# A change to a kernel

A Trainium2 kernel in Tile. Each change is traced through the code before it is run; then its result is given, and at the end why.

## The inputs

From the reference program:

~~~python
D_MODEL = 1024
BATCH = 1
SEQ = 2048
DEPTH = 2
GRID_W = 64
CTX_LEN = 256
D_MIX = D_MODEL
N_GROUPS = 4
GROUP_W = D_MIX // N_GROUPS
HEAD_DIM = 64
NORM_EPS = 1e-6
ROPE_BASE = 10000.0
NEG_INF = -1e30
CONV_W = 4
LRU_BLOCKS = GROUP_W // HEAD_DIM
LRU_BLOCK = GROUP_W // LRU_BLOCKS
LRU_C = 8.0
GDN_HEADS = GROUP_W // HEAD_DIM
GDN_CHUNK = 64
GDN_INV_STEPS = GDN_CHUNK.bit_length() - 2
RET_HEADS = GROUP_W // HEAD_DIM
RET_CHUNK = 64
SWA_HEADS = GROUP_W // HEAD_DIM
SWA_KV_HEADS = 2
SWA_GROUP = SWA_HEADS // SWA_KV_HEADS
SWA_KV_W = SWA_KV_HEADS * HEAD_DIM
WINDOW = 128
SWA_BLOCK = WINDOW
IN_SPLITS = (
    ('lru_x', GROUP_W), ('lru_z', GROUP_W),
    ('gdn_qkv', 3 * GROUP_W), ('gdn_z', GROUP_W), ('gdn_alpha', 2 * GDN_HEADS), ('gdn_beta', 2 * GDN_HEADS),
    ('ret_q', GROUP_W), ('ret_k', GROUP_W), ('ret_v', GROUP_W), ('ret_z', GROUP_W),
    ('swa_q', GROUP_W), ('swa_k', SWA_KV_W), ('swa_v', SWA_KV_W), ('swa_z', GROUP_W),
)
~~~

The reference program's inputs, by name, type and shape:

~~~text
x: float32 [1, 2048, 1024]
c: float32 [1, 1024]
ctx: float32 [1, 256, 1024]
c_ctx: float32 [1024]
w_mod: float32 [2, 1024, 3072]
b_mod: float32 [2, 3072]
pre_norm_g: float32 [2, 1024]
post_norm_g: float32 [2, 1024]
w_in: float32 [2, 1024, 3344]
w_out: float32 [2, 1024, 1024]
lru_conv_w: float32 [2, 4, 256]
lru_conv_b: float32 [2, 256]
lru_w_r: float32 [2, 2, 4, 64, 64]
lru_b_r: float32 [2, 2, 256]
lru_w_i: float32 [2, 2, 4, 64, 64]
lru_b_i: float32 [2, 2, 256]
lru_lambda: float32 [2, 2, 256]
gdn_conv_w: float32 [2, 4, 768]
gdn_a_log: float32 [2, 2, 4]
gdn_dt_bias: float32 [2, 2, 4]
gdn_norm_g: float32 [2, 64]
ret_decay_logit: float32 [2, 2, 4]
swa_sink: float32 [2, 4]
~~~

## The kernel

This version passes the check below. Parts that the changes do not touch are left out, as marked.

~~~python
import concourse.bass as bass
import concourse.tile as tile
from concourse import mybir
F32 = mybir.dt.float32
F32R = mybir.dt.float32r
BF = mybir.dt.bfloat16
F16 = mybir.dt.float16
AF = mybir.ActivationFunctionType
ALU = mybir.AluOpType
AX = mybir.AxisListType
PSUM = bass.MemoryType.PSUM
DRAM = bass.MemoryType.DRAM
D = 1024
KT = 8
NT = 18
NB = 9
NTOK = 2304
# ... lines 18 to 20 left out
W_AB, W_AF, W_B, W_C = 0, 272, 1296, 2320
# ... lines 22 to 29 left out
R_W = 2140
ORDER_B = [1, 0] + list(range(17, 1, -1))
CORDER_B = [3, 2, 1, 0] + list(range(35, 3, -1))
# ... lines 33 to 39 stand in the diff
        self.x, self.ctx, self.cpk, self.w_mod = x, ctx, cpk, w_mod
        self.fpk, self.rpk, self.w_in, self.w_out, self.lru_w = fpk, rpk, w_in, w_out, lru_w
        self.consts, self.rope, self.out = consts, rope, out
# ... lines 43 to 54 stand in the diff
        tc = self.tc
        with tc.tile_pool(name="dram", bufs=1, space=DRAM) as self.dp, \
             tc.tile_pool(name="const", bufs=1) as self.cp, \
# ... lines 58 to 67 stand in the diff
    def weave(self, streams):
        now = 0.0
        live = [[g, 0.0, None] for g in streams]
        while live:
            pick = None
            for st in live:
                if st[2] is not None:
# ... lines 75 to 77 left out
                if st[1] <= now:
                    pick = st
                    break
            if pick is None:
                rest = [st[1] for st in live if st[2] is None]
                assert rest, "streams wait for each other"
# ... lines 84 to 111 left out
    def setup(self):
        nc, cp, dp = self.nc, self.cp, self.dp
        C = self.t(cp, [128, C_W], "C")
        nc.sync.dma_start(C, self.consts)
        self.C = C
        self.id = C[:, C_ID:C_ID + 128]
        self.bfid = self.t(cp, [128, 128], "bfid", BF)
        nc.vector.tensor_copy(self.bfid, self.id)
        self.bfm = self.t(cp, [128, 256], "bfm", BF)
        nc.vector.tensor_copy(self.bfm, C[:, C_ML:C_ML + 256])
        self.id16 = self.t(cp, [128, 128], "id16", F16)
        nc.vector.tensor_copy(self.id16, self.id)
        self.i16 = self.t(cp, [128, 64], "i16", F16)
        nc.vector.tensor_copy(self.i16, C[:, C_I64:C_I64 + 64])
        self.n16 = self.t(cp, [128, 64], "n16", F16)
# ... lines 127 to 134 left out
        self.x1 = self.t(dp, [NTOK, D], "x1")
        self.modd = self.t(dp, [DEPTH, 2, 3 * D], "modd")
# ... lines 137 to 148 left out
        self.law = self.t(dp, [NB, 128, 2, 2, 256], "lawd")
# ... lines 150 to 175 left out
    def mod_scale(self, mp):
        nc = self.nc
        cs = self.t(mp, [128, 16], "cs")
        nc.sync.dma_start(cs, self.cpk)
        th = self.t(mp, [128, 16], "cth")
        nc.scalar.activation(th, cs, AF.Tanh, scale=0.5)
        nc.vector.tensor_scalar(cs, cs, 0.5, None, op0=MULT)
        self.csil = self.t(self.lp, [128, 16], "csil")
        nc.vector.scalar_tensor_tensor(self.csil, th, 1.0, cs, op0=ADD, op1=MULT)
    def mod(self, l, part, mp, bufs):
        nc = self.nc
        n = 2 - part
        ps = self.sc()
        for kt in range(KT):
            wt = self.t(mp, [128, n * 1024], f"wmod{part}", bufs=bufs)
            nc.sync.dma_start(wt, self.w_mod[l, kt * 128:(kt + 1) * 128, part * 2048:part * 2048 + n * 1024])
            for j in range(2 * n):
                nc.tensor.matmul(ps[32 * j:32 * j + 2, :512], self.csil[:, 2 * kt:2 * kt + 2], wt[:, 512 * j:512 * j + 512],
                                 start=kt == 0, stop=kt == KT - 1, tile_position=(0, 32 * j))
            yield 0.9, 6
        row = self.t(mp, [128, 2, 256], "cth2").rearrange("p a n -> p (a n)")
        for j in range(2 * n):
            nc.vector.tensor_copy(row[32 * j:32 * j + 2], ps[32 * j:32 * j + 2, :512])
            nc.sync.dma_start(self.modd[l, :, part * 2048 + 512 * j:part * 2048 + 512 * j + 512], row[32 * j:32 * j + 2])
# ... lines 200 to 216 left out
    def norm_block(self, b, pool):
# ... lines 218 to 237 left out
        for k2 in range(KT // 2):
# ... lines 239 to 243 left out
            h = self.t(pool, [128, 2, 256], "nh", bufs=2)
# ... lines 245 to 262 left out
    def load_w(self, src, off, stage):
        nc = self.nc
        ws = [self.t(self.wp, [128, 2, 1024], "w", F32R, 8) for _ in range(KT)]
        n = 0
        for i in range(2):
            sl = slice(i * 512, i * 512 + 512)
            for kt, w in enumerate(ws):
                pool, tag, bufs = stage[n % len(stage)]
                n += 1
                raw = self.t(pool, [128, 512], tag, bufs=bufs)
                nc.sync.dma_start(raw, src[kt * 128:(kt + 1) * 128, off + i * 512:off + i * 512 + 512])
                nc.scalar.copy(w[:, 0, sl], raw)
                (nc.gpsimd if kt % 2 else nc.vector).tensor_tensor(w[:, 1, sl], raw, w[:, 0, sl].bitcast(F32), op=SUB)
        return ws
    def dense_tok(self, ps, hh, s, ws, c0, n):
        for kt in range(KT):
            sl = slice(s * 128, (s + 1) * 128)
            self.mm(ps, hh[:, 0, kt, sl], ws[kt][:, 0, c0:c0 + n], kt == 0, False)
            self.mm(ps, hh[:, 0, kt, sl], ws[kt][:, 1, c0:c0 + n], False, False)
            self.mm(ps, hh[:, 1, kt, sl], ws[kt][:, 0, c0:c0 + n], False, kt == KT - 1)
# ... lines 283 to 285 left out
    def dense_tok2(self, ps, hh, s, ws):
        sl = slice(s * 128, (s + 1) * 128)
        for kt in range(KT):
            for a, c in ((0, 0), (0, 1), (1, 0)):
                for k in range(2):
                    self.mm(ps[k], hh[:, a, kt, sl], ws[kt][:, c, 512 * k:512 * k + 512], kt == 0 and a + c == 0, kt == KT - 1 and a == 1)
            yield 1.3, 0
    def dense_feat(self, ps, hh, ws, c0):
        for kt in range(KT):
            sl = slice(c0, c0 + 128)
            self.mm(ps, ws[kt][:, 0, sl], hh[:, 0, kt], kt == 0, False)
            self.mm(ps, ws[kt][:, 1, sl], hh[:, 0, kt], False, False)
            self.mm(ps, ws[kt][:, 0, sl], hh[:, 1, kt], False, kt == KT - 1)
# ... lines 299 to 303 left out
        self.nc.vector.scalar_tensor_tensor(dst, tmp, 1.0, src, op0=ADD, op1=MULT)
    def layer(self, l):
        tc = self.tc
# ... lines 307 to 324 stand in the diff
        nc.sync.dma_start(raw, self.w_in[l, :, W_AB:W_AB + 272].rearrange("(k p) n -> p k n", p=128))
        nc.scalar.copy(wt[:, 0], raw)
        nc.vector.tensor_tensor(wt[:, 1], raw, wt[:, 0].bitcast(F32), op=SUB)
        wt = [wt[:, :, kt] for kt in range(KT)]
        wf = self.w
        cw = self.t(pa, [128, 6, 4], "gcw")
        nc.vector.tensor_scalar(cw.rearrange("p f k -> p (f k)"), self.f[:, F_GCW:F_GCW + 24], 0.5, None, op0=MULT)
        self.ab = self.t(self.lp, [128, NT, 16], "ab")
        self.lru_setup(pa)
        self.lprev = None
        self.hh, self.normed, self.dense = {}, -1, -1
        def norms():
            for b in range(NB):
                yield lambda b=b: self.dense >= b - 2
                yield from self.norm_block(b, pa)
        xbs = {}
        def dense():
            for b in range(NB):
                yield lambda b=b: self.normed >= b
                hh = self.hh[b]
                xb = self.t(pa, [128, 8, 272], "xb", bufs=2)
                xbs[b] = xb
                for f2 in range(4):
                    ps = self.pd() if f2 % 2 else self.pg()
                    p3 = ps.rearrange("p (i n) -> p i n", i=2)
                    for i in range(2):
                        f = 2 * f2 + i
                        yield from self.dense_feat(p3[:, i], hh, wf, f * 128)
                    nc.scalar.copy(xb[:, 2 * f2:2 * f2 + 2, 2:258], p3)
                if b <= 1:
                    nc.gpsimd.memset(xb[:, :, 0:2], 0.0)
                else:
                    nc.gpsimd.tensor_copy(xb[:, :, 0:2], xbs[b - 1][:, :, 256:258])
                    nc.gpsimd.tensor_copy(xbs[b - 1][:, :, 258:259], xb[:, :, 2:3])
                if b == 0 or b == NB - 1:
                    nc.gpsimd.memset(xb[:, :, 258:259], 0.0)
                self.dense = b
                for s in range(2):
                    t = 2 * b + s
                    ps = self.pd() if s else self.pg()
                    yield from self.dense_tok(ps[:, :272], hh, s, wt, 0, 272)
                    nc.scalar.copy(self.ab[:, t], ps[:, :16])
                    if t >= 2 or not self.last:
                        th = self.t(pa, [128, 256], "azt")
                        zz = self.t(pa, [128, 256], "azz", bufs=2)
                        self.silu2(zz, th, ps[:, 16:272])
                        nc.sync.dma_start(self.gz[t], zz)
            self.w = self.load_w(self.w_in[l], W_B, [(pa, "nx", 3)] * 3 + [(pa, "nj", 1)] + [(pa, "nh", 2)] * 2)
            with self.tc.high_priority(1000):
                self.gdn_gates(pa)
        def convs():
            for b in range(NB):
                need = b if b in (0, NB - 1) else b + 1
                yield lambda need=need: self.dense >= need
                self.conv_block(b, xbs[b], cw, pa)
                yield from self.lru_block(b, xbs[b], pa)
        self.weave([norms(), convs(), dense()])
    def conv_block(self, b, xb, cw, pa):
        nc = self.nc
        fl = lambda a: a.rearrange("p f n -> p (f n)")
        for f2 in range(3):
            z = self.t(pa, [128, 2, 256], "cz", bufs=2)
            for i in range(2):
                f = 2 * f2 + i
                nc.vector.tensor_scalar(z[:, i], xb[:, f, 0:256], cw[:, f, 0:1], None, op0=MULT)
                for j in range(1, 4):
                    nc.vector.scalar_tensor_tensor(z[:, i], xb[:, f, j:j + 256], cw[:, f, j:j + 1], z[:, i], op0=MULT, op1=ADD)
            th = self.t(pa, [128, 2, 256], "cth2")
            nc.scalar.activation(th, z, AF.Tanh)
            nc.vector.scalar_tensor_tensor(fl(z), fl(th), 1.0, fl(z), op0=ADD, op1=MULT)
            nc.sync.dma_start(self.hg[b, :, 2 * f2:2 * f2 + 2], z)
    def pass_b(self, pp):
# ... lines 397 to 406 stand in the diff
        self.gA = [[self.t(pp, [128, 8, 2, 64], f"gA{i}{j}", F16) for j in range(2)] for i in range(2)]
        self.gfree = list(self.gA)
        self.gYT = self.t(pp, [128, 8, 2, 64], "gYT", F16)
        for Z in self.gA[0] + self.gA[1] + [self.gYT]:
            nc.gpsimd.memset(Z, 0.0)
# ... lines 412 to 418 stand in the diff
                yield lambda i=i: self.taken >= i
                if i % 2 == 0:
                    hh = self.load_h(t // 2)
                if i == NT - 1:
                    pa_, pb_ = self.pd(), self.pd()
                    yield from self.dense_tok2((pa_, pb_), hh, t % 2, wb)
                else:
                    pa_ = self.pd()
                    yield from self.dense_tok(pa_, hh, t % 2, wb, 0, 512)
                    pb_ = self.pd()
                    yield from self.dense_tok(pb_, hh, t % 2, wb, 512, 512)
                rets.append((t, pa_, pb_))
            yield lambda: not self.busy[0]
            self.w = self.load_w(self.w_in[l], W_C, [(pp, tag, 1) for tag in ("law", "gh6", "ggcB", "gF", "gbm")])
        rets = []
        self.taken = 0
        def ret():
            for t in SEQ:
                yield lambda: len(rets) > 0
                steps = self.ret_tile(*rets.pop(0), pp)
                yield from (self.ahead(steps, 1500) if t in SEQ[:3] else steps)
# ... lines 440 to 447 left out
    def ret_setup(self, sp):
        nc, C = self.nc, self.C
# ... lines 450 to 454 left out
        self.rD = self.t(sp, [128, 2, 2, 128], "rD")
        tmp = self.t(sp, [128, 4, 64], "rota").rearrange("p (d a) e -> p d (a e)", d=2)
        for h in range(4):
# ... lines 458 to 460 left out
            nc.vector.tensor_tensor(self.rD[:, h % 2, h // 2], tmp[:, 0], tmp[:, 1], op=ADD)
# ... lines 462 to 471 left out
    def rotate(self, dst, src, n, cos, sin, pool):
        nc = self.nc
        a = self.t(pool, [128, 4, 64], "rota")
        nc.vector.tensor_tensor(a[:, :n], src.rearrange("p (h d) -> p h d", d=64), cos[:, None].to_broadcast([128, n, 64]), op=MULT)
        c = self.t(pool, [128, 4, 2, 32], "rotb")
# ... lines 477 to 479 left out
    def ret_tile(self, t, pa, pb, pp):
        nc = self.nc
        q_on = t >= 2 or not self.last
        qk = self.t(pp, [128, 512], "rqk")
        v = self.t(pp, [128, 256], "rv")
        nc.scalar.copy(v, pb[:, :256])
        if q_on:
            th = self.t(pp, [128, 4, 64], "rota").rearrange("p a b -> p (a b)")
# ... lines 488 to 516 left out
        pt = self.pm()
# ... lines 518 to 567 left out
    def ret_out(self, t, pp):
# ... lines 569 to 574 left out
        o0 = self.t(pp, [128, 256], "roo")
        nc.sync.dma_start(o0, self.Or[t])
        zz = self.t(pp, [128, 256], "roz")
        nc.sync.dma_start(zz, self.rz[t])
        po = self.pm()
        for h in range(4):
            self.mm(po[:, h * 64:(h + 1) * 64], q[:, h * 128:(h + 1) * 128], S[:, h * 64:(h + 1) * 64])
# ... lines 582 to 587 left out
        sq = self.t(pp, [128, 4, 64], "rosq")
# ... lines 589 to 595 left out
        pt = self.pm()
        for i in range(2):
            nc.tensor.transpose(pt[:, i * 128:(i + 1) * 128], o0[:, i * 128:(i + 1) * 128], self.id)
        y = self.t(pp, [128, 2, 128], "roy")
        nc.scalar.copy(y, pt[:, :256].rearrange("p (i n) -> p i n", i=2))
        nc.sync.dma_start(self.yT[t // 2, :, 4:6, s * 128:(s + 1) * 128], y)
        yield 0.22, 0
    def gdn_gates(self, sp):
        nc, C, lp = self.nc, self.C, self.lp
        f = lambda a: a.rearrange("p t u -> p (t u)")
        al = self.t(sp, [128, 18, 8], "gal")
        nc.vector.tensor_tensor(al, self.ab[:, :, 0:8], self.rb[:, None, 0:8].to_broadcast([128, NT, 8]), op=ADD)
        g = self.t(sp, [128, 18, 8], "gg")
        self.softplus(sp, f(g), f(al), 144, "g")
        ea = self.t(sp, [128, 8], "gea")
# ... lines 611 to 616 left out
        ps = self.sc()
        self.mm(ps[:, 0:144], C[:, C_TRIF:C_TRIF + 128], f(g))
        self.mm(ps[:, 144:288], C[:, C_TRIB:C_TRIB + 128], f(g))
        self.mm(ps[:, 288:432], C[:, C_BLK:C_BLK + 128], f(g))
# ... lines 621 to 632 left out
        for c in range(2):
            p2 = ps[:, 512 + 144 * c:656 + 144 * c]
            self.mm(p2, C[:, C_SEL + 128 * c:C_SEL + 128 * c + 128], f(g))
# ... lines 636 to 639 left out
        for lo, n in ((0, 16), (16, 2)):
            pt = pts[:, 32 * lo:32 * lo + 128]
            nc.tensor.transpose(pt[:8 * n, 0:128], f(gc)[:, 8 * lo:8 * (lo + n)], self.id)
            st = self.t(sp, [128, 128], "azz", bufs=2)
# ... lines 644 to 650 stand in the diff
        t8 = lambda tag, dt=F32, bufs=1: self.t(pp, [128, 8, 64], tag, dt, bufs)
        p8 = lambda ps: ps.rearrange("p (u e) -> p u e", e=64)
        yield lambda: not self.busy[0]
        self.busy[0] = 1
        h6 = self.t(pp, [128, 6, 128], "gh6")
        nc.sync.dma_start(h6, self.hg[t // 2, :, :, (t % 2) * 128:(t % 2) * 128 + 128])
        gcB = t8("ggcB")
# ... lines 658 to 665 left out
        sq = t8("gF")
        nc.scalar.activation(sq.rearrange("p u e -> p (u e)"), ptk, AF.Square)
        rs = self.t(pp, [128, 8], "grs", bufs=2)
# ... lines 669 to 677 stand in the diff
        b2 = lambda a: a[:, None].to_broadcast([128, 2, 4, 64])
        sc = lambda a: a[:, t].rearrange("p (d h) -> p d h", d=2)[:, :, :, None].to_broadcast([128, 2, 4, 64])
        ms = lambda m: m[:, :, None].to_broadcast([128, 2, 4, 64])
        d4 = lambda a: a.rearrange("p (d h) i -> p d h i", d=2)
        pt = self.pm()
        for i in range(4):
            nc.tensor.transpose(pt[:, i * 128:(i + 1) * 128], qk[:, i * 128:(i + 1) * 128], self.id)
        qkT = self.t(pp, [128, 512], "gqkT")
        nc.scalar.copy(qkT, pt)
        yield 0.44, 0.8
        F = t8("gF")
        nc.gpsimd.tensor_tensor(F, gcB, self.gc[:, t, :, None].to_broadcast([128, 8, 64]), op=SUB)
        nc.vector.scalar_tensor_tensor(F, F, -1.0, F, op0=MULT, op1=MINO)
        nc.scalar.activation(F, F, AF.Exp)
        bm = t8("gbm")
        nc.gpsimd.tensor_tensor(d4(bm), ms(self.mST), sc(self.bt), op=MULT)
# ... lines 694 to 700 stand in the diff
                r = slice(64 * par, 64 * par + 64)
                for c in range(2):
                    cs = slice(64 * c, 64 * c + 64)
                    kk = qkT[r, 256 + hp * 128 + 64 * c:256 + hp * 128 + 64 * c + 64]
                    self.mm(pg[cs, par, hp * 64:hp * 64 + 64], kk, kk)
                    if out_on:
                        self.mm(pg[cs, par, 128 + hp * 64:128 + hp * 64 + 64], kk, qkT[r, hp * 128 + 64 * c:hp * 128 + 64 * c + 64])
        for par in range(2):
            hv = lambda a: a.rearrange("p (d hp par) i -> p d hp par i", d=2, par=2)[:, :, :, par]
            gsrc = lambda o: pg[:, par, o:o + 128].rearrange("p (hp i) -> p hp i", i=64)[:, None].to_broadcast([128, 2, 2, 64])
            nc.vector.tensor_tensor(hv(F), gsrc(0), hv(F), op=MULT)
            if out_on:
                ka = KA[:, :, :, 1].rearrange("p d (hp par) i -> p d hp par i", par=2)[:, :, :, par]
                nc.vector.tensor_tensor(ka, gsrc(128), hv(FI), op=MULT)
        T = bm
        nc.gpsimd.tensor_tensor(T, bm, F, op=MULT)
# ... lines 717 to 726 left out
        diag(lambda r, c: nc.scalar.copy(Ah[r, :, c], T[r]))
# ... lines 728 to 732 left out
        YT = self.gYT
        diag(lambda r, c: nc.vector.tensor_tensor(YT[r, :, c], Ah[r, :, c], lev(0)[r], op=MULT))
        Y = t8("gY", F16)
        diag(lambda r, c: nc.vector.transpose(Y[r], YT[r, :, c]))
        yield 0, 1.5
        for k in range(1, 6):
            p1 = p8(self.pg())
            for u in range(8):
                self.mm(p1[:, u], st(Ah, u), Y[:, u])
            M = t8("gM", F16)
# ... lines 743 to 745 left out
            for u in range(8):
                self.mm(p2[:, u], st(YT, u), M[:, u])
            if k == 5:
                p3 = p8(self.pg())
                for u in range(8):
                    diag(lambda r, c: self.mm(p3[r, u], M[r, u], YT[r, u, c]))
            Y = t8("gY", F16)
            nc.scalar.copy(Y, p2)
            if k == 5:
                diag(lambda r, c: nc.scalar.copy(YT[r, :, c], p3[r]))
# ... lines 756 to 761 left out
        for u in range(8):
            for A in (Ah, Al):
                self.mm(pr[:, u], st(A, u), Y[:, u], False, u == 7 and A is Al)
        self.gfree.append(slot)
        Rh = t8("gRh", F16)
        nc.scalar.mul(Rh, pr, -1024.0)
        Rl = t8("gRl", F16)
# ... lines 769 to 810 left out
        for x in range(2):
            pm = self.pm().rearrange("p (h n) -> p h n", h=4)
            pc = self.pm()[:, :256].rearrange("p (h n) -> p h n", h=4)
# ... lines 814 to 871 left out
    def gdn_out(self, t, pp):
# ... lines 873 to 896 left out
        pt = self.pm()
# ... lines 898 to 903 left out
    def lru_setup(self, sp):
# ... lines 905 to 907 left out
        self.lW = W
        x = self.t(sp, [128, 4], "lx")
        nc.vector.tensor_scalar(x, self.f[:, F_LAM:F_LAM + 4], -1.0, None, op0=MULT)
        lsp = self.t(sp, [128, 4], "lsp")
        self.softplus(sp, lsp, x, 4, "l")
        self.l4 = self.t(sp, [128, 4], "l4")
        nc.vector.tensor_scalar(self.l4, lsp, 4.0, None, op0=MULT)
        self.l4n = self.t(sp, [128, 4], "l4n")
        nc.vector.tensor_scalar(self.l4n, lsp, -4.0, None, op0=MULT)
        self.lbh = self.t(sp, [128, 8], "lbh")
        nc.vector.tensor_scalar(self.lbh, self.f[:, F_BR:F_BR + 8], 0.5, None, op0=MULT)
    def lru_block(self, b, xb, pp):
        nc = self.nc
        f = self.f
        u = self.t(pp, [128, 2, 256], "lu")
        for ft in range(2):
            nc.scalar.activation(u[:, ft], xb[:, 6 + ft, 0:256], AF.Identity, scale=f[:, F_LCW + 4 * ft:F_LCW + 4 * ft + 1], bias=f[:, F_LCB + ft:F_LCB + ft + 1])
            for j in range(1, 4):
                nc.vector.scalar_tensor_tensor(u[:, ft], xb[:, 6 + ft, j:j + 256], f[:, F_LCW + 4 * ft + j:F_LCW + 4 * ft + j + 1], u[:, ft], op0=MULT, op1=ADD)
        aws, ths = [], []
        for d in range(2):
            th = self.t(pp, [128, 2, 256], "lthr"), self.t(pp, [128, 2, 256], "lthi", bufs=2)
            for ft in range(2):
                ps = self.pm().rearrange("p (a n) -> p a n", a=2)
                for ri in range(2):
                    self.mm(ps[:, ri], self.lW[:, d, ri, ft], u[:, ft])
                    k = 4 * ri + 2 * d + ft
                    nc.scalar.activation(th[ri][:, ft], ps[:, ri], AF.Tanh, scale=0.5, bias=self.lbh[:, k:k + 1])
                yield 0.86, 0.5
            aw = self.t(pp, [128, 2, 2, 256], "law", bufs=2)
            a, w = aw[:, 0], aw[:, 1]
            for ft in range(2):
                k = 2 * d + ft
                nc.scalar.activation(a[:, ft], th[0][:, ft], AF.Exp, scale=self.l4n[:, k:k + 1], bias=self.l4n[:, k:k + 1])
                nc.scalar.activation(w[:, ft], th[0][:, ft], AF.Tanh, scale=self.l4[:, k:k + 1], bias=self.l4[:, k:k + 1])
# ... lines 943 to 953 left out
        for ft in range(2):
            init = 0.0 if self.lprev is None else self.lprev[ft]
# ... lines 956 to 960 left out
        nc.sync.dma_start(self.law[b], aws[1])
    def lru_back(self, b, prev, pp):
        nc = self.nc
        hs = []
        for ft in range(2):
            aw = self.t(pp, [128, 2, 256], "law")
            nc.sync.dma_start(aw, self.law[b, :, :, ft])
            h = aw[:, 1]
            init = 0.0 if prev is None else prev[ft]
# ... lines 970 to 973 left out
            if b > 0 or not self.last:
                hf = self.t(pp, [128, 256], "lhf")
                nc.sync.dma_start(hf, self.hl[b, :, ft])
                nc.gpsimd.tensor_tensor(hf, hf, h, op=ADD)
                nc.sync.dma_start(self.hl[b, :, ft], hf)
        return hs
# ... lines 980 to 987 stand in the diff
        def dense():
            for b in range(NB):
                yield lambda b=b: len(pend) < 3
# ... lines 991 to 993 left out
                for s in range(2):
                    t = 2 * b + s
                    ps = self.pd()
                    if on:
                        yield from self.dense_tok(ps, hh, s, wc, 0, 512)
                    else:
                        yield from self.dense_tok(ps[:, 256:], hh, s, wc, 256, 256)
                    qts.append((yield from self.swa_prep(t, ps, on, pp)))
                if on:
                    p3 = self.pd().rearrange("p (i n) -> p i n", i=2)
                    for i in range(2):
                        yield from self.dense_feat(p3[:, i], hh, wc, 512 + i * 128)
                    th = self.t(pp, [128, 2, 256], "szt")
                    zb = self.t(pp, [128, 2, 256], "szb", bufs=2)
# ... lines 1008 to 1011 left out
                    for i in range(2):
                        yield from self.dense_feat(p3[:, i], hh, wc, 768 + i * 128)
                    th = self.t(pp, [128, 2, 256], "szt")
                    zl = self.t(pp, [128, 2, 256], "szl")
                    self.silu2(zl, th, p3)
                    hs = self.t(pp, [128, 2, 256], "shs")
# ... lines 1018 to 1022 left out
            self.w = self.load_w(self.w_out[l], 0, [(pp, tag, 1) for tag in ("sqs", "szt", "szl", "shs")])
        done = []
        t0 = 2 if self.last else 0
        def swa():
            rest = None
            for t in range(t0, NT):
                yield lambda t=t: done or (pend and (t < 2 or t % 2 == 0 or len(pend) > 1))
                for first, second in self.swa_tile(*pend[0], pp):
                    yield from first
                    if rest:
                        yield from rest
# ... lines 1034 to 1036 left out
            yield from rest
        count = [0]
        seq = [t for t in OUT_SEQ if t >= t0]
        def rets():
            for i, t in enumerate(seq):
                yield lambda: self.rstep >= RSTEP[t] and (count[0] >= i - 2 or done)
                yield from self.ret_out(t, pp)
        def gouts():
            for i, t in enumerate(seq):
                yield lambda: self.cstep >= 2 * RSTEP[t] + 1 and (count[0] >= i - 1 or done)
                yield from self.gdn_out(t, pp)
        self.weave([self.gdn_chain(C_HALF, 36), self.ret_scan(R_HALF, NT), swa(), dense(), rets(), gouts()])
    def swa_prep(self, t, ps, q_on, pp):
        nc = self.nc
        tag = "c" if t < 2 else ""
        self.V[t] = self.t(pp, [128, 128], "sV" + tag, bufs=2 if t < 2 else 5)
        nc.scalar.copy(self.V[t], ps[:, 384:512])
        qk = self.t(pp, [128, 384], "sqk")
        if t < 2:
            if q_on:
                nc.scalar.mul(qk[:, :256], ps[:, :256], 0.125)
            nc.scalar.copy(qk[:, 256:], ps[:, 256:384])
        else:
            rp = self.t(pp, [128, 256], "srope", bufs=2)
            nc.sync.dma_start(rp, self.rope[(t - 2) * 128:(t - 1) * 128, 256:512])
            self.rotate(qk[:, :256], ps[:, :256], 4, rp[:, 0:64], rp[:, 64:128], pp)
            self.rotate(qk[:, 256:], ps[:, 256:384], 2, rp[:, 128:192], rp[:, 192:256], pp)
        f32 = lambda a: a.bitcast(F32)
        k2 = qk[:, 256:].rearrange("p (g e) -> p g e", g=2)
        ks = self.t(pp, [128, 3, 2, 64], "sks", F32R)
        nc.scalar.copy(ks[:, 0:2], k2[:, :, None].to_broadcast([128, 2, 2, 64]))
        nc.vector.tensor_tensor(ks[:, 2], k2, f32(ks[:, 0:2, 0]), op=SUB)
        if q_on:
            q2 = qk[:, :256].rearrange("p (x g e) -> p x g e", x=2, g=2)
            qs = self.t(pp, [128, 2, 4, 64], "sqs", F32R)
            nc.scalar.copy(qs[:, :, 0:4:3], q2)
            nc.vector.tensor_tensor(qs[:, :, 1:3], q2, f32(qs[:, :, 0:4:3]), op=SUB)
        yield 0, 4
        pt = self.pm()
        for i in range(3):
            nc.tensor.transpose(pt[:, i * 128:(i + 1) * 128], f32(ks[:, i].rearrange("p a e -> p (a e)")), self.id)
        nc.scalar.copy(self.kS[:, :, t * 128:(t + 1) * 128], pt[:, :384].rearrange("p (a n) -> p a n", a=3))
        yield 0.33, 0
        if not q_on:
            return None
        pt = self.pm()
        qf = f32(qs.rearrange("p x b e -> p (x b e)"))
        for i in range(4):
            nc.tensor.transpose(pt[:, i * 128:(i + 1) * 128], qf[:, i * 128:(i + 1) * 128], self.id)
        qT = self.t(pp, [128, 4, 128], "sqT", F32R, 4)
        nc.scalar.copy(qT, pt.rearrange("p (i n) -> p i n", i=4))
        yield 0.44, 0
        return qT
    def swa_tile(self, t, qT, zb, pp):
# ... lines 1091 to 1103 left out
        y = self.t(pp, [128, 2, 128], "sy", bufs=2)
        P, PT = {}, {}
        def first(hh, g):
            h, j = 2 * g + hh, 2 * hh + g
            r = slice(64 * g, 64 * g + 64)
            ps = self.sc()
            for o, k0, n in parts:
                self.mm(ps[:, o:o + n], qT[:, j], self.kS[:, g, k0:k0 + n], True, False)
            masks = [(i, kt) for i, kt in enumerate(win) if kt != t]
            for o, k0, n in parts:
                self.mm(ps[:, o:o + n], qT[r, j], self.kS[r, 2, k0:k0 + n], False, o == 256 or not masks)
            for i, kt in masks:
                mo = 0 if kt == t - 1 else 128
                self.mm(ps[:, 512 + 128 * i:640 + 128 * i], self.bfid, self.bfm[:, mo:mo + 128], False, (i, kt) == masks[-1])
            pv = ps[:, 256:256 + nk]
            nc.vector.tensor_reduce(m[:, h:h + 1], pv, axis=AX.X, op=MAXO)
            nc.vector.tensor_scalar(m[:, h:h + 1], m[:, h:h + 1], sk[:, h:h + 1], -1.0, op0=MAXO, op1=MULT)
            p = P[hh, g] = self.t(pp, [128, 640], "sP", bufs=2)
# ... lines 1122 to 1127 left out
        def second(hh, g):
            p = P[hh, g]
            pT = PT[g] = self.t(pp, [128, 640], "sPT", bufs=2)
            for a in range(0, nk, 512):
                w = min(512, nk - a)
                pt = self.pg()
                for i in range(w // 128):
                    nc.tensor.transpose(pt[:, i * 128:(i + 1) * 128], p[:, a + i * 128:a + (i + 1) * 128], self.id)
                nc.scalar.copy(pT[:, a:a + w], pt[:, :w])
# ... lines 1137 to 1140 left out
            for i, kt in enumerate(keys):
                for k in range(2):
                    self.mm(po[64 * k:64 * k + 64], self.V[kt][:, 64 * k:64 * k + 64], PT[k][:, i * 128:(i + 1) * 128], i == 0, i == len(keys) - 1)
# ... lines 1144 to 1146 left out
            yield 1.3, 0
        return [(first(hh, g), second(hh, g)) for hh in range(2) for g in range(2)]
    def pass_d(self, pp):
# ... lines 1150 to 1156 stand in the diff
                yield from self.mod(0, 1, pp, 3)
            pg = self.t(pp, [128, D], "x1t", bufs=2)
            nc.sync.dma_start(pg, self.rpk[l:l + 1, R_POST:R_POST + D].to_broadcast([128, D]))
            bg = self.t(pp, [128, D], "x1t", bufs=2)
            nc.sync.dma_start(bg, self.rpk[l:l + 1, R_BG:R_BG + D].to_broadcast([128, D]))
            for w in range(2):
                nc.sync.dma_start(gp[:, w], self.modd[l, w:w + 1, 2 * D:].to_broadcast([128, D]))
                nc.vector.tensor_tensor(gp[:, w], gp[:, w], bg, op=ADD)
                nc.vector.tensor_tensor(gp[:, w], gp[:, w], pg, op=MULT)
            ready.append(-1)
            if l == 0:
                for part in range(2):
                    yield from self.mod(1, part, pp, 3)
        b0 = 1 if last else 0
        yTs, ready = {}, []
        def loads():
            for b in range(b0, NB):
                yield lambda b=b: outs[0] >= b - b0 - 1
                yT = self.ht()
                yTs[b] = yT
                for k in range(2):
                    sl = slice(4 * k, 4 * k + 4)
                    raw = self.t(pp, [128, 4, 256], "yr", bufs=2)
                    nc.sync.dma_start(raw, self.yT[b, :, sl])
                    nc.scalar.copy(yT[:, 0, sl], raw)
                    for j in range(2):
                        sl = slice(4 * k + 2 * j, 4 * k + 2 * j + 2)
                        (nc.gpsimd if j else nc.vector).tensor_tensor(yT[:, 1, sl], raw[:, 2 * j:2 * j + 2], yT[:, 0, sl].bitcast(F32), op=SUB)
# ... lines 1185 to 1187 left out
        def proj():
            for b in range(b0, NB):
                yield lambda b=b: b in ready
                yT = yTs[b]
                for s in range(2):
                    t = 2 * b + s
                    po = [self.pg() if s else self.pd() for _ in range(2)]
                    yield from self.dense_tok2(po, yT, s, wo)
                    yield lambda: -1 in ready
                    x1 = self.t(pp, [128, D], "x1t", bufs=2)
# ... lines 1198 to 1202 left out
                    self.rstd(rs, rs, 1.0 / D, 1)
                    xo = self.t(pp, [128, D], "xo", bufs=2)
                    r = t * 128
                    if l == 0:
                        nc.sync.dma_start(xo, self.ctx[r:r + 128] if t < 2 else self.x[r - 256:r - 128])
                    else:
                        nc.sync.dma_start(xo, self.x1[r:r + 128])
                    w = 1 if t < 2 else 0
                    for k in range(2):
                        sl = slice(512 * k, 512 * k + 512)
                        nc.vector.scalar_tensor_tensor(x1[:, sl], po[k], rs, gp[:, w, sl], op0=MULT, op1=MULT)
                    nc.gpsimd.tensor_tensor(x1, x1, xo, op=ADD)
                    if last:
                        nc.sync.dma_start(self.out[r - 256:r - 128], x1)
                    else:
# ... lines 1218 to 1224 stand in the diff
    p = np.arange(128)
    C = np.zeros((128, C_W), np.float32)
    same = (p[:, None] // 64) == (p[None, :] // 64)
# ... lines 1228 to 1254 left out
def _rope():
    import numpy as np
    f32 = np.float32
    def freqs(pos, n):
        inv = f32(10000.0) ** (-np.arange(0, n, 2, dtype=f32) / f32(n))
        return pos[:, None] * inv[None, :].astype(f32)
    t = 2048
    row = np.repeat(np.arange(t // 64, dtype=f32), 64)
    col = np.tile(np.arange(64, dtype=f32), t // 64)
    a2 = np.concatenate([freqs(row, 32), freqs(col, 32)], axis=-1).astype(f32)
    a1 = freqs(np.arange(t, dtype=f32), 64).astype(f32)
# ... lines 1266 to 1271 left out
def layout(inputs):
    import numpy as np
    g = {k: np.asarray(v) for k, v in inputs.items()}
    L = DEPTH
    a = {}
    a["x"] = g["x"].reshape(2048, D)
    a["ctx"] = g["ctx"].reshape(256, D)
# ... lines 1279 to 1281 left out
    bm = g["b_mod"].reshape(L, 3, D)
    gcw = g["gdn_conv_w"].reshape(L, 4, 6, 128).transpose(0, 3, 2, 1).reshape(L, 128, 24)
    lcw = g["lru_conv_w"].reshape(L, 4, 2, 128).transpose(0, 3, 2, 1).reshape(L, 128, 8)
    a["fpk"] = np.concatenate([fm(g["pre_norm_g"]), fm(bm[:, 0]), fm(bm[:, 1]), gcw, lcw, fm(g["lru_conv_b"]),
# ... lines 1286 to 1288 left out
    w = g["w_in"]
    sl = lambda o, n: w[:, :, o:o + n]
    perm = lambda v: v.reshape(L, D, 2, 2, 64).transpose(0, 1, 3, 2, 4).reshape(L, D, 256)
    a["w_in"] = np.concatenate([sl(1536, 16), sl(1280, 256), sl(512, 768), sl(0, 256), sl(1552, 1024),
# ... lines 1293 to 1321 left out
~~~

## The check

Each version is built for the chip and then run in the instruction-level simulator with its race detector on. The run must end, and the outputs must be finite and agree with the reference within bounds. A version can fail by a data race, a semaphore race, a deadlock, NaN or inf, wrong values, a read of memory that it has not written, or a refusal by the build. The simulator fills memory that was never written with NaN and refuses most reads of bytes that still belong to an earlier tile. Tile gives a tile its slot at its first write; tiles of one tag take their slots in the order in which the code first writes them, while other ready work may be reordered; a deadlock over slots is found when the kernel is built.

## Change 1, to the kernel above

~~~diff
--- before.py
+++ after.py
@@ -33,7 +33,59 @@
 SEQ = [0, 1] + [t for b in range(1, 5) for t in (2 * b, 2 * b + 1, 19 - 2 * b, 18 - 2 * b)]
 RSTEP = [max(t, ORDER_B.index(t)) for t in range(NT)]
 OUT_SEQ = sorted(range(NT), key=lambda t: RSTEP[t])
+U_N, F_N, G_N = 10816, 4352, 6912
+LAY = {
+    "A": ([("cz", 512, 2), ("lthi", 512, 2), ("lu", 512, 1), ("xb", 2176, 2), ("lthr", 512, 1), ("law", 1024, 2), ("lW", 1024, 1)],
+          [("wt", 4352, 1)],
+          [("nx", 1024, 3), ("nj", 512, 1), ("nh", 512, 2), ("azz", 256, 2), ("azt", 256, 1)] + [("sp_" + c, 144, 1) for c in "ayrsq"]
+          + [("gal", 144, 1), ("gg", 144, 1), ("cth2", 512, 1)]),
+    "B": ([("gA10", 512, 1), ("gA11", 512, 1), ("gYT", 512, 1), ("lhf", 256, 1), ("gRh", 256, 1), ("gRl", 256, 1)]
+          + [(f"{n}{w}", k, 1) for w in (1, 2) for n, k in (("gv", 256), ("gqk", 512), ("gKA", 1024))],
+          [("gbm", 512, 1), ("gY", 256, 1), ("gM", 256, 1), ("gv0", 256, 1), ("gqk0", 512, 1), ("gKA0", 1024, 1), ("gA00", 512, 1),
+           ("gA01", 512, 1), ("law", 512, 1)],
+          [("rqk", 512, 1), ("rv", 256, 1), ("rzz", 256, 1), ("rota", 256, 1), ("rotb", 256, 1), ("rdd", 512, 1), ("rrope", 256, 1),
+           ("rqkT", 512, 2), ("ratt", 512, 1), ("ro", 256, 1), ("rD", 512, 1), ("gh6", 768, 1), ("ggcB", 512, 1), ("gF", 512, 1),
+           ("gqkT", 512, 1)]),
+    "C": ([("sqk", 384, 1), ("sks", 384, 1), ("srope", 256, 2), ("rota", 256, 1), ("rotb", 256, 1), ("sVc", 128, 2), ("sV", 128, 5),
+           ("sqs", 512, 1), ("szt", 512, 1), ("szl", 512, 1), ("shs", 512, 1), ("roq", 512, 1), ("goq", 512, 1), ("goS", 512, 1),
+           ("roS", 256, 1), ("roo", 256, 1), ("roz", 256, 1), ("rosq", 256, 1), ("goo", 256, 1), ("gosq", 256, 1), ("goz", 256, 1),
+           ("roy", 256, 1), ("goy", 256, 1), ("sy", 256, 2), ("sPT", 640, 2)],
+          [("sqT", 512, 4), ("szb", 512, 2), ("sP", 640, 2)],
+          [("skS", 6912, 1)]),
+    "D0": ([("xo", 1024, 2), ("", 640, 1), ("yr", 1024, 2), ("wmod1", 1024, 3), ("x1t", 1024, 2)],
+           [("gp", 2048, 1), ("raw", 512, 4)],
+           [("wmod0", 2048, 3), ("cth2", 512, 1)]),
+    "D1": ([("xo", 1024, 2), ("", 640, 1), ("yr", 1024, 2), ("x1t", 1024, 2)], [("gp", 2048, 1)], []),
+}
 R_HALF, C_HALF = 8, 16
+class Area:
+    def __init__(self, tiles, spec):
+        self.tiles, self.at, self.tags = tiles, [0] * len(tiles), {}
+        for k, tag, words, bufs in spec:
+            self.put(tag, words, bufs, k)
+    def put(self, tag, words, bufs, k=None):
+        words = (words + 7) // 8 * 8
+        for i in range(len(self.tiles)) if k is None else (k,):
+            if self.at[i] + words * bufs <= self.tiles[i].shape[1]:
+                break
+        else:
+            raise ValueError(f"no space for {tag}")
+        self.tags[tag] = [i, self.at[i], words, bufs, 0]
+        self.at[i] += words * bufs
+    def take(self, shape, tag, dtype, bufs):
+        n = 1
+        for d in shape[1:]:
+            n *= d
+        if dtype in (F16, BF):
+            n //= 2
+        if tag not in self.tags:
+            self.put(tag, n, bufs or 1)
+        i, at, words, b, c = self.tags[tag]
+        assert n <= words and b >= (bufs or 1), tag
+        self.tags[tag][4] = (c + 1) % b
+        v = self.tiles[i][:, at + c * words:at + c * words + n].bitcast(dtype)
+        names = "abcd"[:len(shape) - 1]
+        return v.rearrange(f"p ({' '.join(names)}) -> p {' '.join(names)}", **dict(zip(names[1:], shape[2:]))) if len(names) > 1 else v
 class Net:
     def __init__(self, tc, x, ctx, cpk, w_mod, fpk, rpk, w_in, w_out, lru_w, consts, rope, out, dbg=None):
         self.tc, self.nc = tc, tc.nc
@@ -43,12 +95,11 @@
         self.dbg = dbg or {}
         self.n = 0
     def t(self, pool, shape, tag, dtype=F32, bufs=None):
+        if isinstance(pool, Area):
+            return pool.take(shape, tag, dtype, bufs)
         self.n += 1
         kw = {} if bufs is None else {"bufs": bufs}
         return pool.tile(shape, dtype, name=f"{tag}_{self.n}", tag=tag, **kw)
-    def plan(self, pool, spec):
-        for tag, n, bufs in spec:
-            self.t(pool, [128, n], tag, bufs=bufs)
     def mm(self, out, lhsT, rhs, start=True, stop=True):
         self.nc.tensor.matmul(out, lhsT, rhs, start=start, stop=stop)
     def run(self):
@@ -58,10 +109,13 @@
              tc.tile_pool(name="lay", bufs=1) as self.lp, \
              tc.tile_pool(name="wpool", bufs=1) as self.wp, \
              tc.tile_pool(name="hpool", bufs=1) as self.hp, \
+             tc.tile_pool(name="upool", bufs=1) as up, \
+             tc.tile_pool(name="fpool", bufs=1) as self.fp, \
              tc.tile_pool(name="psd", bufs=2, space=PSUM) as self.psd, \
              tc.tile_pool(name="psg", bufs=2, space=PSUM) as self.psg, \
              tc.tile_pool(name="psc", bufs=1, space=PSUM) as self.psc, \
              tc.tile_pool(name="psm", bufs=2, space=PSUM) as self.psm:
+            self.U = self.t(up, [128, U_N], "U")
             self.setup()
             for l in range(DEPTH):
                 self.layer(l)
@@ -307,18 +361,18 @@
         self.l = l
         self.last = l == DEPTH - 1
         if l == 0:
-            with tc.tile_pool(name="pmod", bufs=1) as pp:
-                self.mod_scale(pp)
-                for _ in self.mod(0, 0, pp, 4):
-                    pass
-                self.w = self.load_w(self.w_in[0], W_AF, [(pp, "raw", 8)])
-        for name, f in (("pa", self.pass_a), ("pb", self.pass_b), ("pc", self.pass_c), ("pdd", self.pass_d)):
-            with tc.tile_pool(name=name, bufs=1, reuse_waits="tile") as pool:
-                self.ph = name[1].upper()
-                f(pool)
+            pp = Area([self.U], [])
+            self.mod_scale(pp)
+            for _ in self.mod(0, 0, pp, 4):
+                pass
+            self.w = self.load_w(self.w_in[0], W_AF, [(pp, "raw", 8)])
+        for name, f in (("A", self.pass_a), ("B", self.pass_b), ("C", self.pass_c), ("D", self.pass_d)):
+            self.ph = name
+            tiles = [self.U, self.t(self.fp, [128, F_N], "F", F32R if name in "AC" else F32),
+                     self.t(self.fp, [128, G_N], "G", F32R if name == "C" else F32)]
+            f(Area(tiles, [(k, *x) for k in range(3) for x in LAY[name + str(l) if name == "D" else name][k]]))
     def pass_a(self, pa):
         nc, l = self.nc, self.l
-        self.plan(pa, [("nx", 1024, 3), ("nj", 512, 1), ("nh", 512, 2), ("wt", 4352, 1), ("azt", 256, 1), ("azz", 256, 2)])
         self.layer_params(l)
         wt = self.t(pa, [128, 2, KT, 272], "wt", F32R)
         raw = self.t(pa, [128, KT, 272], "xb", bufs=2)
@@ -397,10 +451,6 @@
         nc, l = self.nc, self.l
         wb = self.w
         self.gp = pp
-        self.plan(pp, [("rqk", 512, 1), ("rv", 256, 1), ("rzz", 256, 1), ("rota", 256, 1), ("rotb", 256, 1), ("rdd", 512, 1),
-                       ("rrope", 256, 1), ("rqkT", 512, 2), ("ratt", 512, 1), ("ro", 256, 1), ("rD", 512, 1), ("law", 512, 1),
-                       ("lhf", 256, 1), ("gh6", 768, 1), ("ggcB", 512, 1), ("gF", 512, 1), ("gqk", 512, 3), ("gv", 256, 3), ("gqkT", 512, 1),
-                       ("gbm", 512, 1)])
         with self.tc.high_priority(1000):
             self.ret_setup(pp)
         self.tiles, self.kvs = set(), set()
@@ -412,7 +462,7 @@
         def work(w):
             yield 0, 20 * w
             for t in SEQ[w::3]:
-                yield from self.gdn_tile(t)
+                yield from self.gdn_tile(t, w)
         def dense():
             hh = None
             for i, t in enumerate(SEQ):
@@ -644,7 +694,7 @@
             nc.vector.tensor_copy(st[:8 * n], pt[:8 * n, 0:128])
             nc.sync.dma_start(self.gcd[lo:lo + n].rearrange("t u i -> (t u) i"), st[:8 * n])
         self.gc, self.eg, self.ktl, self.nbeg, self.gt, self.bt = gc, eg, kt, nbeg, gt, bt
-    def gdn_tile(self, t):
+    def gdn_tile(self, t, w):
         nc, pp = self.nc, self.gp
         out_on = t >= 2 or not self.last
         u8 = lambda a: a.rearrange("p (u e) -> p u e", e=64)
@@ -669,9 +719,9 @@
         nc.vector.tensor_reduce(rs, sq, axis=AX.X, op=ADD)
         self.rstd(rs, rs, 1.0, 8)
         nc.vector.tensor_scalar(rs[:, 0:4], rs[:, 0:4], 0.125, None, op0=MULT)
-        qk = self.t(pp, [128, 512], "gqk", bufs=3)
+        qk = self.t(pp, [128, 512], f"gqk{w}")
         nc.vector.tensor_tensor(u8(qk), u8(ptk), rs[:, :, None].to_broadcast([128, 8, 64]), op=MULT)
-        v = self.t(pp, [128, 256], "gv", bufs=3)
+        v = self.t(pp, [128, 256], f"gv{w}")
         nc.scalar.copy(v, ptv[:, :256])
         yield 0.66, 5
         q4, k4 = u8(qk[:, :256]), u8(qk[:, 256:])
@@ -694,7 +744,7 @@
         FI = gcB
         if out_on:
             nc.gpsimd.tensor_tensor(d4(FI), d4(F), ms(self.mI), op=MULT)
-        KA = self.t(pp, [128, 2, 4, 2, 64], "gKA", bufs=3)
+        KA = self.t(pp, [128, 2, 4, 2, 64], f"gKA{w}")
         pg = self.sc().rearrange("p (a n) -> p a n", a=2)
         for hp in range(2):
             for par in range(2):
@@ -980,8 +1030,6 @@
     def pass_c(self, pp):
         nc, l = self.nc, self.l
         wc = self.w
-        self.plan(pp, [("sqk", 384, 1), ("sks", 384, 1), ("sqs", 512, 1), ("srope", 256, 2), ("rota", 256, 1), ("rotb", 256, 1),
-                       ("szt", 512, 1), ("szl", 512, 1), ("shs", 512, 1), ("sVc", 128, 2), ("sV", 128, 5)])
         self.kS = self.t(pp, [128, 3, NTOK], "skS", F32R)
         self.V = {}
         pend = []
@@ -1150,7 +1198,6 @@
         nc, l = self.nc, self.l
         last = self.last
         wo = self.w
-        self.plan(pp, ([("wmod1", 1024, 3), ("wmod0", 2048, 3)] if l == 0 else []) + [("x1t", 1024, 2), ("gp", 2048, 1), ("xo", 1024, 2)])
         gp = self.t(pp, [128, 2, D], "gp")
         def mods():
             if l == 0:
@@ -1218,7 +1265,7 @@
                         nc.sync.dma_start(self.x1[r:r + 128], x1)
                 outs[0] += 1
             if not last:
-                self.w = self.load_w(self.w_in[l + 1], W_AF, [(pp, "raw", 7)])
+                self.w = self.load_w(self.w_in[l + 1], W_AF, [(pp, "wmod1", 3)] * 3 + [(pp, "raw", 4)] * 4)
         self.weave([mods(), loads(), proj()])
 def _consts():
     import numpy as np
~~~

### Trace

1. The diff, hunk by hunk.
 - Constants `U_N, F_N, G_N = 10816, 4352, 6912` and the table `LAY` give word counts and slot counts per tag for phases A, B, C, D0 and D1.
 - Class `Area` hands out slices of up to three big tiles. `put` reserves `words * bufs`; `take` rotates through the slots.
 - `t` routes to `Area.take`, and `plan` is removed.
 - `run` adds pools `upool` and `fpool`, and the tile `self.U` of [128, 10816] F32.
 - `layer`: for l == 0 the pool `pmod` becomes `Area([self.U], [])`. The phase pools become an `Area` over U, F and G.
 - `pass_a` to `pass_d` lose their `plan` calls.
 - `gdn_tile(t, w)` uses `gqk{w}`, `gv{w}` and `gKA{w}` in place of three rotating slots.
 - `pass_d`'s final `load_w` stages through `wmod1` (3) and `raw` (4).

2. The table against its tiles, since the constructor calls `put(tag, words, bufs, k)` with a fixed tile.
 - Phase A, U: cz 1024, lthi 1024, lu 512, xb 4352, lthr 512, law 2048, lW 1024, total 10496 of 10816. F: wt 4352 of 4352. G: nx 3072, nj 512, nh 1024, azz 512, azt 256, five `sp_` tags 720, gal 144, gg 144, cth2 512, total 6896 of 6912.
 - Phase B, U: gA10, gA11, gYT 1536; lhf, gRh, gRl 768; gv, gqk, gKA for two workers 3584; total 5888. F: 512 + 256 + 256 + 256 + 512 + 1024 + 512 + 512 + 512 = 4352, exactly full. G: 512 + 256 + 256 + 256 + 256 + 512 + 256 + 1024 + 512 + 256 + 512 + 768 + 512 + 512 + 512 = 6912, exactly full.
 - The comparison is `<=`, so full tiles are accepted.

3. Phases C and D in the same way.
 - C, F: sqT 2048, szb 1024, sP 1280, total 4352. G: skS 3 * 2304 = 6912.
 - C, U: 384 + 384 + 512 + 256 + 256 + 256 + 640 = 2688; sqs, szt, szl, shs, roq, goq and goS add 3584, giving 6272; roS, roo, roz, rosq, goo, gosq, goz, roy and goy add 2304, giving 8576; sy 512 and sPT 1280 give 10368.
 - D0, U: 2048 + 640 + 2048 + 3072 + 2048 = 9856. F: 2048 + 2048 = 4096. G: 6144 + 512 = 6656.
 - No constructor call meets its limit. The small tags added on demand are partly in omitted lines, so those totals cannot be formed.

4. The one Area with no table is `pp = Area([self.U], [])` for layer 0. Does everything it hands out fit in U? Here `self.at = [0]`, and each new tag goes through `self.put(tag, n, bufs or 1)`.
 - `mod_scale(pp)`: `cs = self.t(mp, [128, 16], "cs")` reserves 16, so at = 16. `th = self.t(mp, [128, 16], "cth")` gives at = 32. `csil` goes to `self.lp`, a real pool, and costs nothing here.
 - `self.mod(0, 0, pp, 4)`: part = 0, so `n = 2 - part` is 2. The first trip, kt = 0, takes `[128, n * 1024]` = 2048 words with tag `wmod0` and bufs = 4. `put` tests 32 + 2048 * 4 = 8224 <= 10816, which holds; at = 8224. Trips kt = 1 to 7 find the tag, pass `n <= words and b >= (bufs or 1)` with 2048 and 4, and rotate slots 1, 2, 3, 0, 1, 2, 3.
 - After the loop, `row = self.t(mp, [128, 2, 256], "cth2")` takes 512: 8224 + 512 = 8736, which holds; at = 8736.

5. Next is `self.load_w(self.w_in[0], W_AF, [(pp, "raw", 8)])`.
 - `ws` takes its eight tiles from `self.wp`, a real pool.
 - For i = 0, kt = 0, `stage[0]` is `(pp, "raw", 8)`, and `raw = self.t(pool, [128, 512], tag, bufs=bufs)` enters `take`. The dtype is F32, so n stays 512.
 - `raw` is not in `self.tags`, because the empty spec made none and no earlier take used that name. `put("raw", 512, 8)` rounds 512 to 512 and needs 4096 words.
 - The test `self.at[i] + words * bufs <= self.tiles[i].shape[1]` reads 8736 + 4096 = 12832 <= 10816, which is false.

6. Can the search go elsewhere, or has space come back? `range(len(self.tiles)) if k is None` is `range(1)`, so U is the only candidate. The for loop ends without `break`, and its `else` runs `raise ValueError(f"no space for {tag}")`. Nothing in `Area` ever lowers `self.at`, so the 8192 words of `wmod0` remain reserved after `mod` has finished. In bytes per partition the request reaches 51328 against 43264, short by 8064. The count does not come from a misread slot number: even `raw` alone beside `wmod0` is 8192 + 4096 = 12288, over 10816.

7. Is that path always taken? `run` calls `self.layer(l)` for l = 0 first, and `if l == 0:` guards exactly this block. `mod` is a generator, but `for _ in self.mod(0, 0, pp, 4): pass` drains it before `load_w`, so `wmod0` and `cth2` are in place. The removed pool `pmod` had no cap other than free SBUF; the new Area is capped by U_N.

8. Remaining places, briefly.
 - Worker tags: `SEQ[w::3]` gives w = 0, 1, 2, and LAY["B"] has all of gv0..2, gqk0..2 and gKA0..2. Sizes match 256, 512 and 2 * 4 * 2 * 64 = 1024. One worker runs its tiles one after another, so a private slot replaces a rotating one in the same program order.
 - The last `load_w` of layer 0 takes 512 words from `wmod1` slots of 1024, with bufs 3 against 3, and from `raw` with 4 against 4. Both asserts hold.
 - `xb` in pass A is taken first as [128, 8, 272] = 2176 words, F32, two slots, which matches.
 - Each phase writes F and G afresh from `self.fp` with tags "F" and "G". The order of those slots depends on Tile's tracking and is not reached.

9. Weighing. The finding of steps 4 to 6 is plain Python arithmetic at trace time, independent of any schedule, and is met before pass A begins. Any hazard in the phase Areas could only come later. The forecast is that building the kernel stops with "no space for raw" during the first weight load.

Verdict before the run: the build refuses it (chance of passing: 2 in 100).

### Result

The version was refused by the build.

~~~text
ValueError: no space for raw
  line 326, in load_w: raw = self.t(pool, [128, 512], tag, bufs=bufs)
  line 99, in t: return pool.take(shape, tag, dtype, bufs)
  line 82, in take: self.put(tag, n, bufs or 1)
  line 72, in put: raise ValueError(f"no space for {tag}")
~~~

## Trying a fix

Steps 4 to 6 found this fault: "no space for raw" is the 12832 words asked of the 10816 in `U`. Three slots of `wmod0`, as `LAY["D0"]` already gives that tag, return 2048 words, keeping all eight `raw` slots and the layout.

~~~diff
--- before.py
+++ after.py
@@ -364,5 +364,5 @@
             pp = Area([self.U], [])
             self.mod_scale(pp)
-            for _ in self.mod(0, 0, pp, 4):
+            for _ in self.mod(0, 0, pp, 3):
                 pass
             self.w = self.load_w(self.w_in[0], W_AF, [(pp, "raw", 8)])
~~~

The requests now end at 32 + 6144 + 512 + 4096 = 10784 words, 32 below the limit. Each `wmod0` slice is read by matmuls traced before its next load, so three slots keep the values. The remaining risk lies in what the refusal hid: small tags added on demand in left-out lines may overfill an `Area`, and interleaved streams may reuse a slice before an older reader is traced. Chance of passing: 66 in 100.

The patched version was refused by the build.

~~~text
DOES NOT COMPILE: [INTERNAL_ERROR] [NCC_INLA001] Unhandled exception with message: === BIR verification failed ===
Reason: Instruction output is consumed by FP32r matmult I-12444 but is not rounded to FP32r
Instruction: I-12429
Opcode: TensorScalarPtr
Instruction Source: (TensorScalarPtr: I-12429)Source Kernel "kernel:"File "kernel.py",line 358
Output index: 0
Argument AP:
Access Pattern: [[4352,128],[1,512]]
Offset: 2048
Memory Location: {F_858_12029}@SB<0,184288>(128x17408)#Internal DebugInfo: <F_858_12029||[128, 4352]>
[cut]
~~~

### A second try, on top of the first

The space fault is gone and hid this one. The writer is likely `silu2` into `szb`: in phase C `sqT` fills words 0 to 2047 of `F`, and offset 2048 begins `szb`. The matmuls in `first` read `sqT` as F32R. The refused words are not words of `sqT`, so the verifier evidently judges the whole memory location `F_858`. The F32 writes of `szb` and `sP` may not share it; `LAY["C"]` put them together. A repair can keep `sqT` among rounded writers only. `G` beside `skS` is such a place, at 6912 + 2048 = 8960 words. Those 2048 words come from `U`, so the total is unchanged; tags of phases A, C and D0 move, and `wmod0` drops to two slots before phase A.

~~~diff
--- before.py
+++ after.py
@@ -34,10 +34,10 @@
 RSTEP = [max(t, ORDER_B.index(t)) for t in range(NT)]
 OUT_SEQ = sorted(range(NT), key=lambda t: RSTEP[t])
-U_N, F_N, G_N = 10816, 4352, 6912
+U_N, F_N, G_N = 8768, 4352, 8960
 LAY = {
-    "A": ([("cz", 512, 2), ("lthi", 512, 2), ("lu", 512, 1), ("xb", 2176, 2), ("lthr", 512, 1), ("law", 1024, 2), ("lW", 1024, 1)],
+    "A": ([("cz", 512, 2), ("xb", 2176, 2), ("law", 1024, 2), ("lW", 1024, 1)],
           [("wt", 4352, 1)],
           [("nx", 1024, 3), ("nj", 512, 1), ("nh", 512, 2), ("azz", 256, 2), ("azt", 256, 1)] + [("sp_" + c, 144, 1) for c in "ayrsq"]
-          + [("gal", 144, 1), ("gg", 144, 1), ("cth2", 512, 1)]),
+          + [("gal", 144, 1), ("gg", 144, 1), ("cth2", 512, 1), ("lthi", 512, 2), ("lu", 512, 1), ("lthr", 512, 1)]),
     "B": ([("gA10", 512, 1), ("gA11", 512, 1), ("gYT", 512, 1), ("lhf", 256, 1), ("gRh", 256, 1), ("gRl", 256, 1)]
           + [(f"{n}{w}", k, 1) for w in (1, 2) for n, k in (("gv", 256), ("gqk", 512), ("gKA", 1024))],
@@ -48,12 +48,12 @@
            ("gqkT", 512, 1)]),
     "C": ([("sqk", 384, 1), ("sks", 384, 1), ("srope", 256, 2), ("rota", 256, 1), ("rotb", 256, 1), ("sVc", 128, 2), ("sV", 128, 5),
-           ("sqs", 512, 1), ("szt", 512, 1), ("szl", 512, 1), ("shs", 512, 1), ("roq", 512, 1), ("goq", 512, 1), ("goS", 512, 1),
+           ("roq", 512, 1), ("goq", 512, 1), ("goS", 512, 1),
            ("roS", 256, 1), ("roo", 256, 1), ("roz", 256, 1), ("rosq", 256, 1), ("goo", 256, 1), ("gosq", 256, 1), ("goz", 256, 1),
            ("roy", 256, 1), ("goy", 256, 1), ("sy", 256, 2), ("sPT", 640, 2)],
-          [("sqT", 512, 4), ("szb", 512, 2), ("sP", 640, 2)],
-          [("skS", 6912, 1)]),
-    "D0": ([("xo", 1024, 2), ("", 640, 1), ("yr", 1024, 2), ("wmod1", 1024, 3), ("x1t", 1024, 2)],
+          [("szb", 512, 2), ("sP", 640, 2), ("sqs", 512, 1), ("szt", 512, 1), ("szl", 512, 1), ("shs", 512, 1)],
+          [("skS", 6912, 1), ("sqT", 512, 4)]),
+    "D0": ([("xo", 1024, 2), ("", 640, 1), ("yr", 1024, 2), ("wmod1", 1024, 3)],
            [("gp", 2048, 1), ("raw", 512, 4)],
-           [("wmod0", 2048, 3), ("cth2", 512, 1)]),
+           [("wmod0", 2048, 3), ("cth2", 512, 1), ("x1t", 1024, 2)]),
     "D1": ([("xo", 1024, 2), ("", 640, 1), ("yr", 1024, 2), ("x1t", 1024, 2)], [("gp", 2048, 1)], []),
 }
@@ -364,10 +364,10 @@
             pp = Area([self.U], [])
             self.mod_scale(pp)
-            for _ in self.mod(0, 0, pp, 3):
+            for _ in self.mod(0, 0, pp, 2):
                 pass
             self.w = self.load_w(self.w_in[0], W_AF, [(pp, "raw", 8)])
         for name, f in (("A", self.pass_a), ("B", self.pass_b), ("C", self.pass_c), ("D", self.pass_d)):
             self.ph = name
-            tiles = [self.U, self.t(self.fp, [128, F_N], "F", F32R if name in "AC" else F32),
+            tiles = [self.U, self.t(self.fp, [128, F_N], "F", F32R if name == "A" else F32),
                      self.t(self.fp, [128, G_N], "G", F32R if name == "C" else F32)]
             f(Area(tiles, [(k, *x) for k in range(3) for x in LAY[name + str(l) if name == "D" else name][k]]))
~~~

In phase C only `skS` and `sqT` stay in `G`, both written as F32R; in phase A `F` holds `wt` alone. The fixed totals fit: A 8448, 4352, 8944; C 8320, 4352, 8960; D0 7808, 4096, 8704; before phase A 32 + 4096 + 512 + 4096 = 8736 of 8768. Small tags keep the room they had. What remains open is another hidden refusal, or slot reuse across interleaved streams that gives wrong values. Chance of passing: 66 in 100.

The patched version passed the check.

The patched version passed, and the patch cures both refusals for the check; it was not run on a chip. No run tested the resized rows or the two `wmod0` slots alone. Naming `silu2` and `szb` as the refused write rests partly on left-out lines, and the pass does not prove it. The patch keeps the three areas and gives up two of the four `wmod0` slots before phase A.

## Why change 1 failed

The first rule is the code's own: `put` accepts a tag only while the running total fits one tile, and `at` never falls. The old `pmod` pool was not limited to a slice of `U`.

The second rule comes from the build's verifier, as read from this one refusal and the layout: where an FP32r matmul reads a memory location, computed results written into that location, like this TensorScalarPtr's, have to be rounded to FP32r, even at words which that matmul does not read. Before the change `sqT` was a pool tile of its own, apart from the tiles of `szb` and `sP`.

On a chip. The build refuses this version, so no program exists and nothing reaches a chip.

The trace in hindsight. The forecast was right. Steps 4 to 6 decided it, and their sums recount correctly, as do the table sums in step 2. Step 3's "No constructor call meets its limit" holds only in the sense that none exceeds it: in phase C the F and G rows each come to exactly the tile size, accepted by `<=`. Step 8's "Each phase writes F and G afresh" is too broad: `LAY["D1"]` has an empty list for G, and tags taken on demand try U first, so nothing printed writes G in that phase.

The trace missed a second fault, which the first one hid. Step 3 counted the words of `sqT`, `szb` and `sP` in one F tile but did not ask which of them an FP32r matmul reads. Beyond the space fault, the first result settles only that nothing earlier stopped the build. For the patched version, the pass also answers the order of the F and G slots and the small tags taken on demand, as far as the check goes.

To carry over. When pools that are freed at scope exit become a bump allocator over a fixed tile, add up every tag placed in each tile, slots included, also for the setup area that has no table, and compare with that tile's width. Then check that no tile mixes operands of FP32r matmuls with computed results that are not rounded to FP32r.
